# A change to a kernel

A Trainium2 kernel in raw Bass. Each change is traced through the code before it is run; then its result is given, and at the end why.

## The inputs

From the reference program:

~~~python
D_MODEL = 2048
BATCH = 1
SEQ = 256
DEPTH = 1
EPS = 1e-6
ROPE_THETA = 10000.0
Q_BLOCK = 128
MLA_HEADS = 8
MLA_Q_RANK = 768
MLA_KV_RANK = 512
MLA_NOPE = 128
MLA_ROPE = 64
MLA_V = 128
MLA_QK = MLA_NOPE + MLA_ROPE
DIFF_HEADS = 8
DIFF_HD = 64
DIFF_VD = 2 * DIFF_HD
PEER_HEADS = 8
PEER_NKEYS = 128
PEER_EXPERTS = PEER_NKEYS * PEER_NKEYS
PEER_QDIM = 256
PEER_HALF = PEER_QDIM // 2
PEER_TOPK = 16
PEER_CHUNK = 128
OFF_CQ = 0
OFF_CKV = OFF_CQ + MLA_Q_RANK
OFF_KR = OFF_CKV + MLA_KV_RANK
OFF_DQ = OFF_KR + MLA_ROPE
OFF_DK = OFF_DQ + DIFF_HEADS * 2 * DIFF_HD
OFF_DV = OFF_DK + DIFF_HEADS * 2 * DIFF_HD
OFF_GATE = OFF_DV + DIFF_HEADS * DIFF_VD
IN_COLS = OFF_GATE + 2 * D_MODEL
DEPTH_2 = 2
RET_HEADS = 4
RET_HEAD_DIM = D_MODEL // 2 // RET_HEADS
RET_WIDTH = RET_HEADS * RET_HEAD_DIM
CONV_WIDTH = D_MODEL - RET_WIDTH
CONV_K = 3
RET_CHUNK = 128
EVEN_IN = 4 * RET_WIDTH + 4 * CONV_WIDTH
ATTN_HEAD_DIM = 64
ATTN_Q_HEADS = D_MODEL // ATTN_HEAD_DIM
WINDOW = 128
def setup_inputs(seed=0):
    out = dict(first_inputs(seed))
    for name, value in second_inputs(seed + 1).items():
        if name != "x":
            out[name + "_2"] = value
    return out
def setup_inputs(seed=0):
    import zlib
    import numpy as np
    out = dict(_drawn_inputs(seed))
    spreads = {}
    factors = {'b_gate': 4.206,
     'g_cq': 5.305,
     'g_ckv': 3.95,
     'od_norm_w_2': 8.0,
     'od_q_norm_w_2': 8.0,
     'od_k_norm_w_2': 8.0,
     'od_sinks_2': 56.242}
    for name, (base, spread) in spreads.items():
        noise = np.random.default_rng([zlib.crc32(name.encode()), seed]).standard_normal(out[name].shape)
        drawn = base * np.exp(spread * noise) if base else spread * noise
        out[name] = __import__('jax').numpy.asarray(drawn.astype(out[name].dtype))
    for name, factor in factors.items():
        out[name] = (out[name] * factor).astype(out[name].dtype)
    return out
~~~

## The kernel

This version passes the check below. Parts that the changes do not touch are left out, as marked.

~~~python
from contextlib import ExitStack
import concourse.bass as bass
from concourse import mybir
import numpy as np
P = 128
T = 256
D = 2048
F32, F32R, U32 = mybir.dt.float32, mybir.dt.float32r, mybir.dt.uint32
ALU, ACT, AX = mybir.AluOpType, mybir.ActivationFunctionType, mybir.AxisListType
EPS = 1e-6
RAW_SLOTS = 4
DEEP_FROM = {4: 4, 5: 5, 6: 72, 7: 73}
# ... lines 13 to 26 left out
AH, AKV, AD = 32, 4, 64
# ... lines 28 to 36 left out
GEMMS = {"w_narrow": (1, 8), "w_att": (8, 8), "w_gate": (8, 8), "w_uq": (3, 3), "w_ukv": (4, 2), "w_oa": (4, 4),
# ... lines 38 to 65 left out
    slots, uses, before = [], [], []
# ... lines 67 to 86 left out
    order, slots, uses, before = None, [], [], []
# ... lines 88 to 120 left out
def build(nc, a, out, x2_dram, gates_dram):
    with ExitStack() as ctx:
# ... lines 123 to 263 left out
        KZ3 = at(88, AKV, 2, T)
# ... lines 265 to 274 left out
        bank = [ctx.enter_context(nc.psum_tensor(f"bank{b}", [P, 512], F32)) for b in range(8)]
# ... lines 276 to 300 left out
        att = [{n: sem(f"att{k}_{n}") for n in ("scores", "masked", "exp", "turned", "taken", "pv", "out")}
# ... lines 302 to 331 left out
        qk_taken = sem("qk_taken")
# ... lines 333 to 346 left out
        def _(sp):
# ... lines 348 to 358 left out
            def load_oin(b):
                g = FIRST["w_oin"] + b
                nb = GEMMS["w_oin"][1]
                sp.wait_ge(lo_ready, 2 * (RAW_LAST[g] + 1))
                sp.dma_start(raw[RAW_SLOT[g]][:, :], a["w_oin"][OIN_ORDER[b // nb] * nb + b % nb])\
# ... lines 364 to 368 left out
            def load_eout(b):
                g = FIRST["w_eout"] + b
                nb = GEMMS["w_eout"][1]
                sp.wait_ge(lo_ready, 2 * (RAW_LAST[g] + 1))
                sp.dma_start(raw[RAW_SLOT[g]][:, :], a["w_eout"][b // nb * nb + (b + nb // 2) % nb])\
# ... lines 374 to 486 left out
                gp.indirect_dma_start(ROWS[ROW_SLOT[m]], None, expert_rows,
                                      bass.IndirectOffsetOnAxis(ap=TAIL_ROW[part][:, i:i + 1], axis=0))\
                  .then_inc(rows_in[ROW_SLOT[m]], 16)
            def take_elem(i):
                gp.indirect_dma_start(TAIL_A[:, i:i + 1], None, all_cells,
                                      bass.IndirectOffsetOnAxis(ap=TAIL_CELL[:, i:i + 1], axis=0))\
                  .then_inc(elems_in[i // TAIL_BATCH], 16)
            tiles = scratch[0:N_CELLS].rearrange("(p j t) -> p j t", j=N_EXPERT_TILES, p=P)
            def take_gates(n):
                if n == EARLY_GROUPS:
                    gp.wait_ge(block_used, 2 * FIRST["w_v"])
                if n < EARLY_GROUPS and n >= EARLY_SLOTS:
                    gp.wait_ge(gated, n - EARLY_SLOTS + 1)
                if n >= EARLY_GROUPS + GATE_SLOTS:
                    gp.wait_ge(gated, n - GATE_SLOTS + 1)
                gp.dma_start(GATE_IN[gate_slot(n)], tiles[:, GATE_GROUP * n:GATE_GROUP * n + GATE_GROUP])\
                  .then_inc(gates_in[gate_slot(n)], 16)
            gp.wait_ge(tail_indexed, 1)
            gp.memset(ACC[0:TAIL], 0.0).then_inc(acc_zeroed, 1)
            gp.wait_ge(x2_saved, 16)
            gp.dma_start(ACC[TAIL:P], x2_dram[DENSE:T]).then_inc(acc_in, 16)
            gp.wait_ge(scattered, 16 * 2 * TOPK * H)
            for n in range(EARLY_GROUPS):
                take_gates(n)
            gp.wait_ge(gated, EARLY_GROUPS)
            for m in range(ROW_SLOTS):
                take_rows(m)
            for k in range(2):
                gp.wait_ge(tail_saved[k], 16 * (N_EXPERT_TILES // 4))
            for i in range(TAIL_BATCH):
                take_elem(i)
            n_elems, n_gates, n_x2 = TAIL_BATCH, EARLY_GROUPS, 0
            for m in range(ROW_SLOTS, TAIL_PARTS):
                j = tail_tile(m)
                while n_gates < N_EXPERT_TILES // GATE_GROUP and GATE_GROUP * (n_gates - GATE_SLOTS + 2) <= j:
                    take_gates(n_gates)
                    n_gates += 1
                take_rows(m)
                if n_elems < min(m // 2 + TAIL_AHEAD, TAIL_STEPS):
                    take_elem(n_elems)
                    n_elems += 1
                if m >= X2_FROM and m % 4 == 0 and n_x2 < 8:
                    c, t = divmod(n_x2, 2)
                    w = slice(c * W, c * W + W)
                    if n_x2 == 0:
                        gp.wait_ge(block_used, 2 * (FIRST["w_v"] + 2 * 54))
                    rows = P if t == 0 else DENSE - P
                    gp.dma_start(H2[0:rows, t, w], x2_dram[t * P:t * P + rows, w]).then_inc(side[5], 16)
                    n_x2 += 1
            gp.wait_ge(rows_used, TAIL_PARTS)
            gp.wait_ge(block_used, 2 * FIRST["w_ein"])
            row("g_final", G_FINAL, 7)
            gp.wait_ge(x3_in, 8)
            load(COS2, a["cos256"], 6)
            load(SIN2, a["sin256"], 6)
            load(DECAY, a["decay"], 6)
            load(CONVW, a["convw"], 6)
            gp.wait_ge(region_free, freed.next())
            row("q_norm", QN, 9)
            row("k_norm", KN, 9)
            row("sinks", SINKS, 9)
            load(COS3, a["cos64"], 9)
            load(SIN3, a["sin64"], 9)
            load(BAND, a["band"], 9)
        SIDE_N = {0: 16, 1: 96, 2: 48, 3: 16, 4: 32, 5: 128, 6: 64, 7: 16, 9: 96, 10: 64}
        def mla_unit(h):
            return dict(qk=[(TT[:, h], TT[:, 12 + h]), (TT[:, 8 + h // 2], KR_HIGH if h % 2 else KR_LOW)],
                        v=[KV[:, t, h * 256 + 128:h * 256 + 256] for t in range(2)],
                        o=[O1[:, t, h * 128:h * 128 + 128] for t in range(2)], vd=128, sink=None,
                        norm=None)
        def diff_unit(u):
            h, w = u // 2, u % 2
            return dict(qk=[(TT_D[:, h], (K_HIGH if w else K_LOW)[:, h])],
                        v=[DD[:, t, 2048 + h * 128:2048 + h * 128 + 128] for t in range(2)],
                        o=[O_D[:, t, h * 128:h * 128 + 128] for t in range(2)], vd=128, sink=None,
                        norm=None)
        def swa_unit(h):
            g = h // (AH // AKV)
            return dict(qk=[(T3[:, h // 2], KZ3[:, g, h % 2])],
                        v=[P3[:, t, 2304 + g * 64:2304 + g * 64 + 64] for t in range(2)],
# ... lines 567 to 579 stand in the diff
        def cols(v, k):
            return [v[:, t, k * 128:k * 128 + 128] for t in range(2)]
        TURNS = {
            "h1": [cols(X, k) for k in range(16)],
            "lat": [cols(CQV, k) for k in range(6)] + [[CQV[:, t, 832 + k * 128:960 + k * 128] for t in range(2)]
                                                       for k in range(4)],
            "mla": [[QM[:, t, h * 192:h * 192 + 128] for t in range(2)] for h in range(8)]
                   + [cols(QRO, k) for k in range(4)]
                   + [[KV[:, t, h * 256:h * 256 + 128] for t in range(2)] for h in range(8)] + [cols(KR2, 0)],
            "oa": [cols(O1, k) for k in range(8)],
            "ob": [cols(O_D, k) for k in range(8)],
            "diff": [cols(DD, k) for k in range(16)],
            "merged": [cols(MERGED, k) for k in range(16)],
            "h2": [cols(X2, k) for k in range(16)],
            "h3": [cols(X3, k) for k in range(16)],
            "ret": [cols(P2, k) for k in range(16)],
            "even": [cols(O2, k) for k in range(8)],
            "conv_z": [[P2[:, t, 5120 + k * 128:5248 + k * 128] for t in range(2)] for k in range(8)],
            "conv_g": [[P2[:, t, 4096 + k * 128:4224 + k * 128] for t in range(2)] for k in range(8)],
            "h4": [cols(X3, k) for k in range(16)],
            "swa": [cols(P3, k) for k in range(16)] + [cols(K3, k) for k in range(4)],
            "o3": [cols(O3, k) for k in range(16)],
        }
        def pairs(name):
            v = TURNS[name]
            return [v[k:k + 2] for k in range(0, len(v), 2)]
        @block.tensor
        def _(pe):
            turns = Count()
            ready = Count()
            def turn_pair(pair):
                n = turns.next()
                if n > 2:
                    pe.wait_ge(turn_out, n - 2)
                dst = bank[4 + n % 2]
                for k, tile in enumerate(pair):
                    for t in range(2):
                        mm = pe.transpose(dst[:, k * T + t * P:k * T + t * P + P], tile[t], ident[:, :])
                mm.then_inc(turned, 1)
            def gemm_chunk(name, c, i, body, width=W, beside=None, slot=0, first_wait=None, feed=None):
                _, nb = GEMMS[name]
                g = FIRST_CHUNK[name] + c
                if i is not None:
                    pe.wait_ge(chunk_out, i * body + g - 1)
                elif g >= 2:
                    pe.wait_ge(chunk_out, g - 1)
                for q in range(nb):
                    b = FIRST[name] + c * nb + q
                    if feed is not None:
                        feed(q)
                    if first_wait is not None:
                        first_wait(q)
                    h_, l_ = hi[b % SPLIT_SLOTS], lo[b % SPLIT_SLOTS]
                    for kk in range(2):
                        there = 2 * b + kk + 1 if i is None else i * (2 * body * nb) + (2 * b + kk + 1)
                        k = 2 * home(name, q) + kk
                        s = slice(kk * width, kk * width + width)
                        first, last = q == 0 and kk == 0, q == nb - 1 and kk == 1
                        acc = [bank[2 * (g % 2) + t][:, 0:width] for t in range(2)]
                        xh = [xt_hi[:, k, t * P:t * P + P] for t in range(2)]
                        xl = [xt_lo[:, k, t * P:t * P + P] for t in range(2)]
                        pe.wait_ge(hi_ready, there)
                        for t in range(2):
                            pe.matmul(acc[t], xh[t], h_[:, s], start=first, stop=False)
                            pe.matmul(acc[t], xl[t], h_[:, s], start=False, stop=False)
                        pe.wait_ge(lo_ready, there)
                        for t in range(2):
                            mm = pe.matmul(acc[t], xh[t], l_[:, s], start=False, stop=last)
                        if width == W:
                            mm.then_inc(block_used, 1)
                    if width < W:
                        mm.then_inc(block_used, 2)
                    if beside is not None:
                        beside(slot + q)
            def feeder(name, wait, lead=LEAD):
                todo = list(enumerate(pairs(name)))
                def feed(q):
                    while todo and todo[0][0] < q + lead:
                        j, pair = todo.pop(0)
                        wait(j)
                        turn_pair(pair)
                return feed
            def late_feeder(name, wait):
                def feed(q):
                    if q in LATE[name]:
                        j = LATE[name][q]
                        wait(j)
                        turn_pair(pairs(name)[j])
                return feed
            def turned_from(n):
                return lambda q: pe.wait_ge(turn_out, n + q + 1)
            def gemm(name, head=0, tail=0, beside=None, first_wait=None, feed=None):
                n, nb = GEMMS[name]
                loops = (n - head - tail) // 2 if n >= 8 else 0
                for c in range(head):
                    gemm_chunk(name, c, None, 0, first_wait=first_wait if c == 0 else None, feed=feed if c == 0 else None)
                if loops:
                    with pe.Fori(0, loops) as i:
                        for c in range(2):
                            gemm_chunk(name, head + c, i, 2)
                for c in range(head + 2 * loops, n):
                    slot = (c - (n - tail)) * nb
                    gemm_chunk(name, c, None, 0, W, beside if slot >= 0 else None, slot,
                               first_wait if c == 0 else None, feed if c == 0 else None)
            def attention_steps(k):
# ... lines 685 to 694 stand in the diff
                            mm = pe.matmul(dst[:, o:o + n], q[:, q0:q0 + 128], kk[:, k0:k0 + n], start=j == 0,
                                           stop=j == len(qk) - 1)
                    mm.then_inc(s["scores"], 1)
                def turn_probs(u):
                    pe.wait_ge(s["exp"], u + 1)
                    nb = len(A["turn_banks"])
                    if u >= nb:
                        pe.wait_ge(s["taken"], u - nb + 1)
                    dst = bank[A["turn_banks"][u % nb]]
                    S = A["S"][u % 3]
                    for j, o in enumerate((0, 129, 257)):
                        mm = pe.transpose(dst[:, j * P:j * P + P], S[:, o:o + 128], ident[:, :])
                    mm.then_inc(s["turned"], 1)
                def values(u):
                    pe.wait_ge(s["taken"], u + 1)
                    nb = len(A["value_banks"])
                    if u >= nb:
                        pe.wait_ge(s["out"], u - nb + 1)
                    pt, dst, vd, v = A["PT"][u % 2], values_at(A, u), U[u]["vd"], U[u]["v"]
                    pe.matmul(dst[:, 0:vd], pt[:, 0:128], v[0], start=True, stop=True)
                    pe.matmul(dst[:, vd:2 * vd], pt[:, 128:256], v[0], start=True, stop=False)
                    pe.matmul(dst[:, vd:2 * vd], pt[:, 256:384], v[1], start=False, stop=True).then_inc(s["pv"], 1)
                return scores, turn_probs, values
            def attention():
                scores, turn_probs, values = attention_steps(0)
                for step in range(H + 1):
                    if step == 2:
                        pe.wait_ge(chunk_out, FIRST_CHUNK["w_oa"])
                    if step < H:
                        scores(step)
                    if step >= 2:
                        turn_probs(step - 2)
                    if step >= 3:
                        values(step - 3)
                    if step in (5, 7):
                        turn_oa(step // 2 - 2)
                pe.wait_ge(att[0]["masked"], H)
                def feed_oa(q):
                    if q == 1:
                        turn_probs(H - 1)
                        values(H - 2)
                        turn_oa(2)
                        values(H - 1)
                    if q == 2:
                        turn_oa(3)
                return feed_oa
            def turn_oa(j):
                pe.wait_ge(att[0]["out"], 2 * j + 2)
                turn_pair(pairs("oa")[j])
            pe.wait_ge(side[0], SIDE_N[0])
            pe.wait_ge(gain_in, 16)
            pe.transpose(bank[6][:, 0:16], gain_rows[64:80, :], ident[64:80, 64:80]).then_inc(gains_turned, 1)
            def x_there(j):
                if j == 1:
                    pe.wait_ge(x_in[4], 16)
                elif j % 2 == 0:
                    pe.wait_ge(x_in[j // 2], 16)
            gemm_chunk("w_narrow", 0, None, 0, width=320, first_wait=turned_from(turns.n), feed=feeder("h1", x_there, 2))
            pe.wait_ge(side[10], SIDE_N[10])
            pe.transpose(bank[7][:, 0:64], gain_rows[0:64, :], ident[0:64, 0:64]).then_inc(gains_turned, 1)
            gemm("w_att", head=2)
            diff_scores, _, _ = attention_steps(1)
            def turn_mixed(h):
                pe.wait_ge(mixed, h + 1)
                if h >= 1:
                    pe.wait_ge(att[1]["taken"], h)
                for j, o in enumerate((0, 129, 257)):
                    mm = pe.transpose(bank[5][:, j * P:j * P + P], S_D[2 * h % 3][:, o:o + 128], ident[:, :])
                mm.then_inc(att[1]["turned"], 1)
            def values_of(h):
                pe.wait_ge(att[1]["taken"], h + 1)
                if h >= 2:
                    pe.wait_ge(att[1]["out"], h - 1)
                pt, dst, v = PT_D[h % 2], values_at(ATT[1], h), ATT[1]["units"][2 * h]["v"]
                pe.matmul(dst[:, 0:VD], pt[:, 0:128], v[0], start=True, stop=True)
                pe.matmul(dst[:, VD:2 * VD], pt[:, 128:256], v[0], start=True, stop=False)
                pe.matmul(dst[:, VD:2 * VD], pt[:, 256:384], v[1], start=False, stop=True).then_inc(att[1]["pv"], 1)
            def beside_gate(slot):
                if slot == 16:
                    pe.wait_ge(tm_ready, ready.next())
# ... lines 775 to 788 left out
                if slot == 60:
                    pe.wait_ge(tm_ready, ready.next())
                    pe.wait_ge(att[1]["taken"], H)
# ... lines 792 to 935 left out
                        expert_v(j, q, FIRST["w_v"] + 2 * j + q, i, False, False)
            for k in range(4):
                j, q = divmod(V_ORDER[k], 2)
                expert_v(j, q, FIRST["w_v"] + 2 * N_EXPERT_TILES - 4 + k, None, False, j == N_EXPERT_TILES - 1)
            def x3_there(j):
                if j % 2 == 0:
                    pe.wait_ge(x3_in, max(j + 2, 4))
            def ret_scores(h):
                if h >= 2:
                    pe.wait_ge(ret_s, h - 1)
                else:
                    pe.wait_ge(turn_out, turns.n)
                for o, k0, q0, n in ((0, 0, 0, 256), (256, 128, 128, 128)):
                    for j in range(2):
                        mm = pe.matmul(bank[4 + h % 2][:, o:o + n], T2[:, 8 + 2 * h + j, k0:k0 + 128],
                                       T2[:, 2 * h + j, q0:q0 + n], start=j == 0, stop=j == 1)
                mm.then_inc(ret_mm, 1)
            def ret_values(h):
                pe.wait_ge(ret_s, h + 1)
                if h >= 2:
                    pe.wait_ge(ret_out, h - 1)
                s, dst = ST[h % 2], bank[6 + h % 2]
                v = [P2[:, t, 2048 + h * RD:2048 + (h + 1) * RD] for t in range(2)]
                pe.matmul(dst[:, 0:256], s[:, 0:128], v[0], start=True, stop=True)
                pe.matmul(dst[:, 256:512], s[:, 128:256], v[0], start=True, stop=False)
                pe.matmul(dst[:, 256:512], s[:, 256:384], v[1], start=False, stop=True).then_inc(ret_o, 1)
            def beside_ein(slot):
                if slot in (13, 40, 70):
                    pe.wait_ge(tm_ready, ready.next())
                if 13 <= slot < 21:
                    turn_pair(pairs("ret")[slot - 13])
                if 23 <= slot < 33 and slot % 2 == 1:
                    h = (slot - 23) // 2
                    if h < RH:
                        ret_scores(h)
                    if h >= 1:
                        ret_values(h - 1)
                if 40 <= slot < 44:
                    turn_pair(pairs("conv_z")[slot - 40])
                if 70 <= slot < 74:
                    turn_pair(pairs("conv_g")[slot - 70])
                if slot == 78:
                    pe.wait_ge(tm_ready, ready.next())
                if slot >= 78:
                    turn_pair(pairs("even")[slot - 78])
            gemm("w_ein", head=2, tail=10, beside=beside_ein, first_wait=turned_from(turns.n),
                 feed=feeder("h3", x3_there))
            first_even = turns.n - 2
            def even_there(j):
                if j == 2:
                    pe.wait_ge(tm_ready, ready.next())
            def even_parts(q):
                if q < 4:
                    pe.wait_ge(conv_lo, q + 1)
                else:
                    pe.wait_ge(turn_out, first_even + q - 3)
            def x4_there(j):
                pe.wait_ge(chunk_out, FIRST_CHUNK["w_eout"] + j // 2 + 1)
            def beside_eout(slot):
                if 24 <= slot < 30:
                    x4_there(slot - 24)
                    turn_pair(pairs("h4")[slot - 24])
            gemm("w_eout", tail=4, beside=beside_eout, first_wait=even_parts, feed=late_feeder("even", even_there))
            first_h4 = turns.n - 6
            scores, turn_probs, values = attention_steps(2)
            qk_turns = Count()
            def turn_qk(pair):
                n = qk_turns.next()
                if n > 1:
                    pe.wait_ge(qk_taken, n - 1)
                for k, tile in enumerate(pair):
                    for t in range(2):
                        mm = pe.transpose(bank[7][:, k * T + t * P:k * T + t * P + P], tile[t], ident[:, :])
                mm.then_inc(qk_turned, 1)
            def beside_oin(slot):
                if slot in (16, 17):
                    if slot == 16:
                        pe.wait_ge(tm_ready, ready.next())
                    turn_qk(pairs("swa")[8 + slot - 16])
                g, part = divmod(slot - 16, 8)
                if 0 <= g < AKV and part in (4, 5):
                    if part == 4:
                        pe.wait_ge(tm_ready, ready.next())
                    turn_qk(pairs("swa")[2 * g + part - 4])
                u = slot - 23
                if 0 <= u < AH:
                    if u % 8 == 0:
                        pe.wait_ge(qk_taken, 2 + 2 * (u // 8 + 1))
                    scores(u)
                if 0 <= u - 3 < AH:
                    turn_probs(u - 3)
                if 0 <= u - 5 < AH:
                    values(u - 5)
                if 65 <= slot < 71:
                    if slot % 2 == 1:
                        pe.wait_ge(tm_ready, ready.next())
                    turn_pair(pairs("o3")[slot - 65])
            gemm("w_oin", tail=9, beside=beside_oin, first_wait=turned_from(first_h4), feed=late_feeder("h4", x4_there))
            first_o3 = turns.n - 6
            def o3_there(j):
                if j == 6:
                    pe.wait_ge(tm_ready, ready.next())
            gemm("w_oout", first_wait=turned_from(first_o3), feed=late_feeder("o3", o3_there))
        @block.scalar
        def _(act):
            steps = Count()
            turns = Count()
            norms = Count()
            norms.next()
            gives = Count()
            def done(ins):
                ins.then_inc(act_step, 1)
                act.wait_ge(act_step, steps.next())
            def split(b, i=None, per=0, width=BLOCK, parts=2):
                if i is None and b >= N_BLOCKS:
                    return
                s, d = RAW_SLOT[b], b % SPLIT_SLOTS
                if i is None:
                    act.wait_ge(raw_loaded[s], 16 * RAW_USE[b])
                else:
                    act.wait_ge(raw_loaded[s], i * (16 * per // RAW_SLOTS) + 16 * RAW_USE[b])
                for part in range(parts):
                    used = 2 * (b - SPLIT_SLOTS) + (2 // parts) * (part + 1)
                    if i is not None:
                        act.wait_ge(block_used, i * (2 * per) + used)
                    elif b >= SPLIT_SLOTS:
                        act.wait_ge(block_used, used)
                    c = slice(part * width // parts, (part + 1) * width // parts)
                    act.activation(hi[d][:, c], raw[s][:, c], ACT.Copy).then_inc(hi_ready, 2 // parts)
            def gemm(name, head=0, tail=0, beside=None, beside_head=None, feed=None):
                n, nb = GEMMS[name]
                width = 640 if name == "w_narrow" else BLOCK
                loops = (n - head - tail) // 2 if n >= 8 else 0
                b0 = FIRST[name] + 1
                if feed is not None:
                    feed(-1)
                def plain(q):
                    split(b0 + q, width=width if q < n * nb - 1 else BLOCK, parts=1 if width < BLOCK and q < n * nb - 1 else 2)
                    if feed is not None and q < nb:
                        feed(q)
                for q in range(head * nb):
                    plain(q)
                    if beside_head is not None:
                        beside_head(q)
                if loops:
                    with act.Fori(0, loops) as i:
                        for q in range(2 * nb):
                            split(b0 + head * nb + q, i, 2 * nb)
                for q in range((head + 2 * loops) * nb, n * nb):
                    plain(q)
                    if beside is not None and q >= (n - tail) * nb:
                        beside(q - (n - tail) * nb)
            def gain_pair(name, g, j):
                n = turns.next()
                act.wait_ge(turned, n)
                for e in range(2):
                    k = 2 * home(name, j) + e
                    ins = act.activation(xt_hi[:, k], bank[4 + n % 2][:, e * T:e * T + T], ACT.Copy,
                                         scale=gain[:, g + 2 * j + e:g + 2 * j + e + 1])
                ins.then_inc(turn_hi, 1)
            def plain_pair(name, j):
                n = turns.next()
                act.wait_ge(turned, n)
                k = 2 * home(name, j)
                act.activation(xt_hi[:, k:k + 2], bank[4 + n % 2][:, :].rearrange("p (k t) -> p k t", t=T), ACT.Copy)\
                   .then_inc(turn_hi, 1)
            def whole(give, lead=LEAD):
                def feed(q):
                    for j in range(0 if q < 0 else min(8, lead + q), min(8, lead + q + 1)):
                        give(j)
                return feed
# ... lines 1107 to 1126 left out
            def attention_steps(k):
                A, s = ATT[k], att[k]
                U = A["units"]
                def exp(u):
                    act.wait_ge(s["masked"], u + 1)
                    S = A["S"][u % 3]
# ... lines 1133 to 1137 left out
                def take(u):
# ... lines 1139 to 1141 left out
                    src = bank[A["turn_banks"][u % len(A["turn_banks"])]]
                    act.activation(A["PT"][u % 2], src[:, 0:384], ACT.Copy).then_inc(s["taken"], 1)
# ... lines 1144 to 1187 left out
            def take_mixed(h):
                act.wait_ge(att[1]["turned"], h + 1)
                if h >= 2:
                    act.wait_ge(att[1]["pv"], h - 1)
                act.activation(PT_D[h % 2], bank[5][:, 0:384], ACT.Copy).then_inc(att[1]["taken"], 1)
# ... lines 1193 to 1399 left out
            def beside_oin(slot):
# ... lines 1401 to 1415 left out
                if 0 <= g < AKV and part == 0:
# ... lines 1417 to 1419 left out
                if 0 <= g < AKV and part == 2:
# ... lines 1421 to 1436 left out
        def _(dve):
# ... lines 1438 to 1455 left out
            def gemm(name, take, head=0, tail=0, beside=None, beside_head=None, feed=None, spread=False):
                n, nb = GEMMS[name]
# ... lines 1458 to 1461 left out
                def chunk(c, i):
                    b = FIRST[name] + 1 + c * nb
                    g = FIRST_CHUNK[name] + c
                    for q in range(nb):
                        split(b + q, i, 2 * nb, width if q < nb - 1 else BLOCK, 1 if width < BLOCK and q < nb - 1 else 2)
# ... lines 1467 to 1470 left out
                        if c < head and beside_head is not None:
                            beside_head(c * nb + q)
                        if c >= n - tail and i is None:
                            beside((c - (n - tail)) * nb + q)
                    if i is None:
                        dve.wait_ge(block_used, 2 * (b + nb - 1))
                    else:
                        dve.wait_ge(block_used, i * (4 * nb) + 2 * (b + nb - 1))
# ... lines 1479 to 1490 left out
                for c in range(head + 2 * loops, n):
                    chunk(c, None)
            def span(c, i, o=0):
                return slice(o + c * W, o + c * W + W) if i is None else bass.ds(i * (2 * W) + (o + c * W), W)
            def copy_to(dst):
                return lambda c, i, t, acc: dve.tensor_copy(dst[:, t, span(c, i)], acc[:, :])
            def plain_pair(name, j):
                n = turns.next()
                dve.wait_ge(turn_hi, n_hi.next())
                k = 2 * home(name, j)
                dve.tensor_tensor(xt_lo[:, k:k + 2], bank[4 + n % 2][:, :].rearrange("p (k t) -> p k t", t=T),
                                  xt_hi[:, k:k + 2].bitcast(F32), ALU.subtract).then_inc(turn_out, 1)
            def gain_pair(name, g, j):
                n = turns.next()
                dve.wait_ge(turn_hi, n_hi.next())
                for e in range(2):
                    k = 2 * home(name, j) + e
                    ins = dve.scalar_tensor_tensor(out=xt_lo[:, k], in0=bank[4 + n % 2][:, e * T:e * T + T],
                                                   scalar=gain[:, g + 2 * j + e:g + 2 * j + e + 1],
                                                   in1=xt_hi[:, k].bitcast(F32), op0=ALU.mult, op1=ALU.subtract)
                ins.then_inc(turn_out, 1)
            def whole(give, lead=LEAD):
                def feed(q):
                    for j in range(0 if q < 0 else min(8, lead + q), min(8, lead + q + 1)):
                        give(j)
                return feed
            def late(name, give):
                def feed(q):
                    if q in LATE[name]:
                        give(LATE[name][q])
                return feed
            def sum_squares(n):
                dve.wait_ge(squared, n)
                done(dve.tensor_reduce(ss[:, 0:2], ssq[:, 0:8].rearrange("p (t n) -> p t n", t=2), AX.X, ALU.add))
                dve.sem_inc(norm_in, 1)
            def root_to(dst):
                dve.wait_ge(norm_root, roots.next())
                done(dve.reciprocal(dst, root[:, 0:2]))
            def turn_halves(low, high, cols):
                n = turns.next()
                dve.wait_ge(turned, n)
                dve.tensor_copy(low, bank[4 + n % 2][0:64, 0:cols])
                dve.tensor_copy(high, bank[4 + n % 2][64:128, 0:cols]).then_inc(turn_out, 1)
            def turn_take(name, dst, j):
                k = len(pairs(name)[j])
                n = turns.next()
                dve.wait_ge(turned, n)
                dve.tensor_copy(dst[:, 2 * j:2 * j + k].rearrange("p a b -> p (a b)"), bank[4 + n % 2][:, 0:k * T])\
                   .then_inc(turn_out, 1)
            n_hi = Count()
            def ready():
                dve.sem_inc(tm_ready, 1)
            def norm(src, dst, gain, ask=True, ask_next=False):
                if ask:
                    dve.sem_inc(norm_in, 2)
                for t in range(2):
                    dve.wait_ge(norm_root, roots.next())
                    done(dve.reciprocal(rstd[:, t:t + 1], root[:, t:t + 1]))
                    done(dve.scalar_tensor_tensor(out=dst[:, t], in0=src[:, t], scalar=rstd[:, t:t + 1], in1=gain,
                                                  op0=ALU.mult, op1=ALU.mult))
                    if ask_next:
                        dve.sem_inc(norm_in, 1)
            def rope(src, dst, n, d, cos, sin, scratch):
                h = d // 2
                rot = scratch[:, 0:n * d].rearrange("p (n d) -> p n d", n=n)
                dve.tensor_tensor(rot[:, :, 0:h], src[:, :, h:d], sin[:, 0:h].unsqueeze(1).to_broadcast([P, n, h]),
                                  ALU.mult)
                done(dve.tensor_tensor(rot[:, :, h:d], src[:, :, 0:h],
                                       sin[:, h:d].unsqueeze(1).to_broadcast([P, n, h]), ALU.mult))
                done(dve.tensor_tensor(src, src, cos.unsqueeze(1).to_broadcast([P, n, d]), ALU.mult))
                for x in dst:
                    ins = dve.tensor_tensor(x, src, rot, ALU.add)
                done(ins)
            def heads(v, n):
                return v.rearrange("p (n d) -> p n d", n=n)
            def attention_steps(k):
                A, s = ATT[k], att[k]
                U = A["units"]
                def mask(u):
                    S, sink = A["S"][u % 3], U[u]["sink"]
# ... lines 1571 to 1577 stand in the diff
                    dve.scalar_tensor_tensor(out=S[:, 0:128], in0=acc[:, 0:128], scalar=scale[0],
                                             in1=A["mask"][:, 0:128], op0=ALU.mult, op1=ALU.add)
                    done(dve.scalar_tensor_tensor(out=S[:, 129:385], in0=acc[:, 128:384], scalar=scale[1],
                                                  in1=A["mask"][:, 128:384], op0=ALU.mult, op1=ALU.add))
                    for qb in range(2):
                        j = 2 * (u % 8) + qb
                        ins = dve.tensor_reduce(nmax[:, j:j + 1], seg(S, qb, sink is not None), AX.X, ALU.max,
                                                negate=True)
                    ins.then_inc(s["masked"], 1)
                def take(u):
                    dve.wait_ge(s["pv"], u + 1)
                    j = 2 * (u % 8)
                    vd, o = U[u]["vd"], U[u]["o"]
                    done(dve.reciprocal(rsum[:, j:j + 2], sums[:, j:j + 2]))
                    for t in range(2):
                        acc = values_at(A, u)[:, t * vd:(t + 1) * vd]
                        ins = dve.tensor_scalar(o[t], acc, rsum[:, j + t:j + t + 1], None, ALU.mult)
                    ins.then_inc(s["out"], 1)
                return mask, take
            def attention():
                mask, take = attention_steps(0)
                for step in range(H):
                    mask(step)
                    if step == H - 1:
                        plain_pair("w_oa", 0)
                    if step >= 3:
                        take(step - 3)
                take(H - 3)
                plain_pair("w_oa", 1)
                def feed_oa(q):
                    if q == 0:
                        take(H - 2)
                        plain_pair("w_oa", 2)
                        take(H - 1)
                        dve.wait_ge(att[0]["out"], H)
                        dve.sem_inc(region_free, 1)
                    if q == 1:
                        plain_pair("w_oa", 3)
                return feed_oa
            def gate(n):
                dve.wait_ge(gates_in[gate_slot(n)], 16 * gate_round(n))
                dve.wait_ge(chunk_out, FIRST_CHUNK["w_u"] + GATE_GROUP * (n + 1))
                g = GALL[:, GATE_GROUP * n:GATE_GROUP * n + GATE_GROUP]
                dve.tensor_tensor(g, g, GATE_IN[gate_slot(n)], ALU.mult).then_inc(gated, 1)
            done(dve.memset(eps[:, :], EPS))
            dve.sem_inc(norm_in, 1)
            dve.wait_ge(gains_turned, 1)
            done(dve.tensor_copy(gain[:, 0:16], bank[6][:, 0:16]))
            dve.sem_inc(gains_ready, 1)
            split(0, width=640, parts=1)
            gemm("w_narrow", lambda c, i, t, acc: dve.tensor_copy(CQV[:, t, 512:832], acc[:, 0:320]),
                 feed=whole(lambda j: gain_pair("w_narrow", G_H1, j), 2))
            def head_att(slot):
                if slot == 2:
                    dve.wait_ge(gains_turned, 2)
                    done(dve.tensor_copy(gain[:, 16:80], bank[7][:, 0:64]))
                    done(dve.tensor_tensor(gain[:, G_E:G_E + 16], gain[:, G_E:G_E + 16], gain[:, G_F:G_F + 16], ALU.mult))
                    dve.sem_inc(gains_ready, 1)
                if slot == 6:
                    root_to(rs_h1)
                    for t in range(2):
                        v = CQV[:, t, 512:832]
                        ins = dve.tensor_scalar(v, v, rs_h1[:, t:t + 1], None, ALU.mult)
                    done(ins)
            def take_att(c, i, t, acc):
                dst = DD[:, t, span(c - 2, i)] if c >= 2 else CQV[:, t, 0:512] if c else CQV[:, t, 832:1344]
                return dve.tensor_scalar(dst, acc[:, :], rs_h1[:, t:t + 1], None, ALU.mult)
            gemm("w_att", take_att, head=2, beside_head=head_att)
            dve.wait_ge(side[2], SIDE_N[2])
            mul = lambda v, w: dve.tensor_tensor(v, v, w, ALU.mult)
            diff_mask, _ = attention_steps(1)
            def mix(h):
                dve.wait_ge(att[1]["exp"], 2 * h + 2)
                j = 4 * (h % 4)
                first, second = S_D[2 * h % 3], S_D[(2 * h + 1) % 3]
                ratio = rsum[:, j + 2:j + 4]
                done(dve.reciprocal(ratio, sums[:, j + 2:j + 4]))
                done(dve.scalar_tensor_tensor(out=ratio, in0=ratio, scalar=lam[:, 0:1], in1=sums[:, j:j + 2],
                                              op0=ALU.mult, op1=ALU.mult))
                for qb, cols_ in enumerate((slice(0, 128), slice(129, 385))):
# ... lines 1658 to 1661 left out
            def take_of(h):
                dve.wait_ge(att[1]["pv"], h + 1)
# ... lines 1664 to 1668 left out
                ins.then_inc(att[1]["out"], 1)
# ... lines 1670 to 1734 left out
            dve.wait_ge(att[1]["out"], H)
# ... lines 1736 to 2221 left out
            def take_qk(j):
                n = qk_turns.next()
                dve.wait_ge(qk_turned, n)
                if j >= 8:
# ... lines 2226 to 2228 left out
                    dve.tensor_copy(KZ3[64:128, g:g + 2, 1], k[64:128]).then_inc(qk_taken, 1)
                    return
                dve.tensor_copy(T3[:, 2 * j:2 * j + 2].rearrange("p a b -> p (a b)"), bank[7][:, :]).then_inc(qk_taken, 1)
# ... lines 2232 to 2236 left out
            def beside_oin(slot):
# ... lines 2238 to 2286 left out
                if 0 <= g < AKV:
# ... lines 2288 to 2361 left out
def prepare(v):
# ... lines 2363 to 2365 left out
    att = np.concatenate([w_in[:, ckv:kr], w_in[:, cq:512], w_in[:, dq:gate]], 1)
    u = v["expert_u"][0].reshape(NKEYS, NKEYS, 2, 8, P)
    ev = v["expert_v"][0].reshape(NKEYS, NKEYS, 2, BLOCK)
    a = {
        "w_narrow": _blocks(narrow, 320), "w_att": _blocks(att), "w_gate": _blocks(w_in[:, gate:]),
# ... lines 2371 to 2402 left out
~~~

## The check

Each version is built for the chip and then run in the instruction-level simulator with its race detector on. The run must end, and the outputs must be finite and agree with the reference within bounds. A version can fail by a data race, a semaphore race, a deadlock, NaN or inf, wrong values, a read of memory that it has not written, or a refusal by the build. The simulator fills memory that was never written with NaN and refuses most reads of bytes that still belong to an earlier tile.

## Change 1, to the kernel above

~~~diff
--- before.py
+++ after.py
@@ -567,13 +567,16 @@
                         o=[O3[:, t, h * 64:h * 64 + 64] for t in range(2)], vd=64, sink=h,
                         norm=[RS3[:, 36 * t + h:36 * t + h + 1] for t in range(2)])
         ATT = [dict(units=[mla_unit(h) for h in range(H)], scale=MLA_SCALE, mask=CAUSAL, S=S_1, PT=PT_1,
-                    score_banks=(0, 1), turn_banks=(2, 3), value_banks=(6, 7)),
+                    scores=((0, 0), (1, 0)), turn_banks=(2, 3), value_banks=(6, 7)),
                dict(units=[diff_unit(u) for u in range(2 * H)], scale=DIFF_SCALE, mask=CAUSAL, S=S_D, PT=PT_D,
-                    score_banks=(4,), turn_banks=(5,), value_banks=(6, 7)),
+                    scores=((4, 0),), turn_banks=(5,), value_banks=(6, 7)),
                dict(units=[swa_unit(h) for h in range(AH)], scale=None, mask=BAND, S=S_3, PT=PT_3,
-                    score_banks=(4,), turn_banks=(5,), value_banks=(6,))]
+                    scores=((4, 0), (6, P)), turn_banks=(5,), value_banks=(6,))]
         def values_at(A, u):
             return bank[A["value_banks"][u % len(A["value_banks"])]][:, 0:2 * A["units"][u]["vd"]]
+        def scores_at(A, u):
+            n, o = A["scores"][u % len(A["scores"])]
+            return bank[n][:, o:o + 3 * P]
         def seg(S, qb, sink):
             o, n = (0, 128) if qb == 0 else (129, 256)
             return S[:, o:o + n + (1 if sink else 0)]
@@ -685,10 +688,10 @@
                 A, s = ATT[k], att[k]
                 U = A["units"]
                 def scores(u):
-                    nb = len(A["score_banks"])
+                    nb = len(A["scores"])
                     if u >= nb:
                         pe.wait_ge(s["masked"], u - nb + 1)
-                    dst = bank[A["score_banks"][u % nb]]
+                    dst = scores_at(A, u)
                     qk = U[u]["qk"]
                     for o, q0, k0, n in ((0, 0, 0, 128), (128, 128, 0, 256)):
                         for j, (q, kk) in enumerate(qk):
@@ -1571,7 +1574,7 @@
                     dve.wait_ge(s["scores"], u + 1)
                     if u >= 3:
                         dve.wait_ge(s["turned"], (u - 3) // 2 + 1 if k == 1 else u - 2)
-                    acc = bank[A["score_banks"][u % len(A["score_banks"])]]
+                    acc = scores_at(A, u)
                     if sink is not None:
                         dve.tensor_copy(S[:, 128:386:257], SINKS[:, sink:sink + 1].to_broadcast([P, 2]))
                     scale = U[u]["norm"] or [A["scale"]] * 2
~~~

### Trace

1. The diff, hunk by hunk.
- Hunk 1: `score_banks` becomes `scores`, a list of (bank, column) pairs. ATT[0] gets (0,0),(1,0) and ATT[1] gets (4,0), as before. ATT[2] grows from one slot to two: (4,0) and (6,128). The new `scores_at` returns `bank[n][:, o:o + 384]`.
- Hunk 2: in the PE `scores`, `nb` becomes 2 for k=2, which changes the wait on `s["masked"]`. `dst` becomes `scores_at(A, u)`.
- Hunk 3: in the DVE `mask`, `acc` becomes `scores_at(A, u)`.

2. Shapes and k=0, k=1. `scores` writes `dst[:, 0:128]` and `dst[:, 128:384]`. `mask` reads `acc[:, 0:128]` and `acc[:, 128:384]`. All four lie inside a 384-column view. For (6,128) the view is bank 6 columns 128:512, which ends exactly at 512 fp32, so each matmul output stays in one bank. For k=0 and k=1 the banks, offsets and `nb` are unchanged, so the emitted addresses and waits are identical. The printed ScalarE `exp` and `take` use `A["S"]` and `turn_banks`, not the renamed key.

3. Layout of bank 6 for k=2. `swa_unit` has `vd=64` and `value_banks=(6,)`, so `values_at` gives `bank[6][:, 0:128]`. Odd units now place scores in `bank[6][:, 128:512]`. The columns are disjoint, but both regions are in the same bank and cover all 128 partitions, hence all four quadrants. Bank 6 now has four users:
- PE `values(u)` writes 0:128.
- DVE `take(u)` reads 0:128.
- PE `scores(odd u)` writes 128:512.
- DVE `mask(odd u)` reads 128:512.

4. Does the score slot protect itself? With `nb = 2`, `scores(u)` waits `masked >= u - 1`, meaning masks 0..u-2 are complete. `scores(3)` waits for 2, so mask(1) has finished reading bank 6. `scores(31)` waits for 30, which covers mask(29). `masked` is incremented by the `tensor_reduce` that follows `done(...)` on the second PSUM read. `mask(u)` waits `scores >= u + 1`, incremented on the last score matmul. Reuse of columns 128:512, and of bank 4 by even units, is ordered byte for byte. The first read, mask(1), follows scores(1), which writes all 384 columns.

5. Do the written-bits clash? Each swa unit has one `qk` pair, so each score matmul has `start=True` and `stop=True`. `values` issues three matmuls in a row, `start=True`, `start=True`, `start=False`, with no score matmul between them. MATMULs start and complete in program order, so the accumulation into columns 64:128 finds its bits set by the matmul just before it. A later `start=True` clears bits and leaves data, so DVE reads of either region get the right numbers. No wrong values arise from the flags.

6. The PE schedule in `beside_oin`, with `u = slot - 23`:
- slot 24: scores(1) into bank 6, no `masked` wait since 1 < 2.
- slot 28: scores(5) into bank 6 after `masked >= 4`; turn_probs(2) after `exp >= 3` and `taken >= 2`; values(0) into bank 6 after `taken >= 1`.
- slot 29: scores(6) into bank 4 after `masked >= 5`; values(1) after `out >= 1`.
- slot 30: scores(7) into bank 6 after `masked >= 6`; values(2) after `out >= 2`.
- slot 54: scores(31) after `masked >= 30`; values(26) after `out >= 26`.

7. Is values(0) ordered against mask(5)? At slot 28 scores(5) raises `scores` to 6. `mask(5)` needs `scores >= 6` and `turned >= 3`, and the second comes from turn_probs(2) in the same slot. DVE may then read `bank[6][:, 128:256]`. The next PE instruction group is values(0), writing `bank[6][:, 0:128]`. Its waits are `taken >= 1` only, and the earlier PE waits give `masked >= 4`, `exp >= 3` and `taken >= 2`. None implies `masked >= 6`. PE first learns `masked >= 6` at slot 30, after values(0) and values(1) have been issued. So values(0) is not ordered after mask(5).

8. The other direction: does mask(5) come after values(0)? `mask` itself waits on `scores` and `turned` only, both incremented by PE instructions that precede values(0). It would be ordered if DVE ran take(0), which waits `pv >= 1`, before mask(5). The DVE `beside_oin` lines are left out, so both orders are followed.
- mask(5) before take(0): mask(5) and values(0) are unordered on bank 6. This is a PE write beside a DVE read.
- take(0) before mask(5): values(0) is then complete. values(1) at slot 29 waits `out >= 1`, given by take(0), and scores(6) before it gives `masked >= 5` only; whether the `qk_taken >= 5` wait of `turn_qk` in the same slot also covers mask(5) hangs on the left-out lines. If it does not, DVE goes from take(0) to mask(5) while PE may write values(1). take(1) with `pv >= 2` before mask(5) would close this too. But values(1) is issued after scores(6), which needs only `masked >= 5`, so that order is possible. Then values(2) is issued after scores(7) and `masked >= 6`, which closes this pair.

9. In that last order, does another pair open? With take(1) before mask(5), the steady order is take(u-4) before mask(u). scores(7) at slot 30 writes bank 6 after `masked >= 6`, which covers take(1). take(2) needs values(2), which completes after scores(7). scores(9) at slot 32 waits `masked >= 8`, covering mask(7) and so take(3). values(3) and values(4) follow the same pattern as values(1) and values(2). This one order is clean if it holds at single-unit steps. It also makes mask(5) wait for values(1), which PE issues one slot after scores(5). A lag of take(u-3) before mask(u) is a deadlock: mask(5) would need values(2), which sits behind scores(7) and `masked >= 6`.

10. Which orders does the passing version allow? There `scores(u)` waited `masked >= u`. values(1) sits behind scores(6), which needed `masked >= 6`, that is mask(5). take(1) before mask(5) would then have been a cycle: mask(5) after take(1), take(1) after values(1), values(1) after mask(5). The passing version ends, and the DVE order is untouched by the diff, so mask(5) precedes take(1). The clean order of step 9 is excluded. One of the two open cases of step 8 likely holds: mask(5) is unordered against values(0) or against values(1). The same repeats for every odd unit up to 31.

11. Does a disjoint column range make that legal? The Trainium skill, page "PSUM — Partial Sum Buffer", states that two different engines on one bank and quadrant at once raise a collision error, whether they touch the same bytes or disjoint columns, and that PSUM has to be guarded by bank and quadrant rather than by address. Columns 0:128 and 128:512 of bank 6 share every quadrant. Before the change mask read bank 4 only, and bank 6 alternated strictly between `values` and `take` through `pv` and `out`.

12. Deadlock. The only changed wait is weaker, `masked >= u - 1` in place of `masked >= u`, and no increment moved. No new cycle can form.

13. Weighing. Bounds, flags, byte-level reuse and progress all close, the reuse at `pe.wait_ge(s["masked"], u - nb + 1)`. What stays open is a PE write of `values` into `bank[6][:, 0:128]` with no semaphore ordering it against the DVE read of `bank[6][:, 128:512]` in `mask` of an odd unit, first around slots 28 and 29 with mask(5). The missing order is fixed by the program text, while the bytes differ, so the fault is a bank conflict. The forecast is a data race on PSUM bank 6.

Verdict before the run: it fails with a data race (chance of passing: 24 in 100).

### Result

The version failed with a data race.

~~~text
PsumBankConflict: PSUM bank conflict (core 0): DVE READ(bank6) and the earlier PE WRITE(bank6) both use PSUM bank 6, partitions 0-31, and nothing orders them: the earlier instruction is PE instruction #12674 and engine DVE is only synchronized with PE instructions through #12671.
Prior Instruction I-14466 :  PE Matmult out=[dt.float32@bank6_set+64:[[512, 128], [1, 64]]] in=[dt.float32@hall_set+11008:[[32768, 128], [1, 64]], dt.float32@hall_set+30720:[[32768, 128], [1, 128]]] start_tensor_calc=False stop_tensor_calc=True tile_size=(128, 128) tile_position=(0, 0)  update:S[att2_pv]++1
Current Instruction I-29124 : DVE TensorScalarPtr out=[dt.float32@hall_set+30016:[[32768, 128], [1, 128]]] in=[dt.float32@bank6_set+128:[[512, 128], [1, 128]], dt.float32@rs3_set+5:[[72, 128], [1, 1]], dt.float32@hall_set+19968:[[32768, 128], [1, 128]]] op0=AluOpType.mult reverse0=False op1=AluOpType.add reverse1=False apply_transpose=False is_tensor_scalar_addr=False is_scalar_tensor_tensor=True is_tensor_tensor_scan=False negate_second_output=False 
~~~

## Trying a fix

Step 8 found it: `rs3_set+5` marks mask(5), reading `bank6_set+128`; PE #12674 is the last matmul of values(0), while DVE knows PE only through #12671. Odd scores need a bank apart from `values`; bank 7 serves for units 1 and 3 of each eight.

~~~diff
--- before.py
+++ after.py
@@ -572,5 +572,6 @@
                     scores=((4, 0),), turn_banks=(5,), value_banks=(6, 7)),
                dict(units=[swa_unit(h) for h in range(AH)], scale=None, mask=BAND, S=S_3, PT=PT_3,
-                    scores=((4, 0), (6, P)), turn_banks=(5,), value_banks=(6,))]
+                    scores=((4, 0), (7, 0), (4, 0), (7, 0), (4, 0), (4, 0), (4, 0), (4, 0)),
+                    turn_banks=(5,), value_banks=(6,))]
         def values_at(A, u):
             return bank[A["value_banks"][u % len(A["value_banks"])]][:, 0:2 * A["units"][u]["vd"]]
@@ -689,5 +690,7 @@
                 U = A["units"]
                 def scores(u):
-                    nb = len(A["scores"])
+                    places = A["scores"]
+                    nb = next(d for d in range(1, len(places) + 1)
+                              if places[(u - d) % len(places)] == places[u % len(places)])
                     if u >= nb:
                         pe.wait_ge(s["masked"], u - nb + 1)
@@ -1020,4 +1023,6 @@
                     if part == 4:
                         pe.wait_ge(tm_ready, ready.next())
+                    if part == 4 and g >= 1:
+                        pe.wait_ge(att[2]["masked"], 8 * g - 4)
                     turn_qk(pairs("swa")[2 * g + part - 4])
                 u = slot - 23
~~~

Bank 6 returns to `values` alone. The `qk_taken` wait at every eighth unit frees bank 7 before units 1 and 3; `masked >= 8 * g - 4` guards the next `turn_qk`. Bank 4 waits for its previous user. Each `masked` wait was already implied at that place in the passing version, so no deadlock should arise. Four of eight units keep a changed bank. The remaining risk is a user of bank 7 in left-out lines. Chance of passing: 89 in 100.

The patched version passed the check.

The run confirms that the patched version, not run on a chip, passes the whole check; it proves no hunk alone. The patch cures the fault: `values` alone keeps bank 6. It gives up part of the change: only units 1 and 3 of each eight score in bank 7. The forecast's "Four of eight units keep a changed bank" is false; four units, 1 to 4, get a weaker `masked` wait, and the others wait for the unit before.

## Why change 1 failed

The Trainium skill, page "PSUM — Partial Sum Buffer", gives the rule, which the check enforces: two engines must not use one bank and quadrant unordered, even on disjoint columns. Before the change `mask` read bank 4, and `pv` and `out` alternated `values` with `take` on bank 6.

A chip could be harmed too (not run), whenever the two accesses overlap in time: the same page reports a collision error and mostly wrong data for colliding reads.

The trace in hindsight. Steps 7 and 11 decide the case and hold in what the verdict takes from them: values(0) is not ordered after mask(5), and disjoint columns do not excuse it. Two statements are too strong. Step 7 says that PE first learns `masked >= 6` at slot 30, after values(1): if mask(5) comes before take(0), the wait `out >= 1` of values(1) in slot 29 already implies mask(5), and only values(0) stays unordered against it. Step 13 names only `values` against `mask` as open: step 9 checked `scores` of odd units against `take` for the clean order alone, and in the orders that step 10 leaves, `masked >= 6` before scores(7) does not cover take(1). That second pair is open unless mask(7), which waits for scores(7), comes before take(1), and the left-out DVE lines decide that. Moving odd scores off bank 6, as the patched version does, rules out both pairs.

Step 8 lacked the left-out DVE `beside_oin` lines and followed both orders, and step 10 excluded the clean one because it would have been a cycle in the original kernel. The message settles step 8 for its first case, mask(5) before take(0): had take(0) come first, its wait on `pv` would have synchronized DVE with PE #12674. Step 10's repetition up to unit 31 is not shown by the run, as the message reports one pair. Step 2's remark on ScalarE covers printed lines only.

To carry over. When a change packs a second region into free columns of a PSUM bank already in use, list every PE write and every DVE or ScalarE access to that bank and quadrant. Find the semaphore waits, direct or through a chain, that order each cross-engine pair, because waits that guard only each region's own columns are not enough.
